# A change to a kernel

A Trainium2 kernel in raw Bass. Each change is traced through the code before it is run; then its result is given, and at the end why.

## The inputs

From the reference program:

~~~python
D_MODEL = 1024
BATCH = 1
SEQ = 512
DEPTH = 1
CHUNK = 64
HEAD_DIM = 64
N_HEADS_FOX = 8
N_HEADS_CHUNK = 8
WIDTH_FOX = N_HEADS_FOX * HEAD_DIM
WIDTH_CHUNK = N_HEADS_CHUNK * HEAD_DIM
LEFT_CHUNKS = 8
BAND_CHUNKS = LEFT_CHUNKS + 1
REL_CLIP = 128
Q_BLOCK = 128
D_FF = 2816
CONV_WIDTH = 3
LN_EPS = 1e-5
N_MOD = 6
PROJ_SIZES = (WIDTH_FOX, WIDTH_FOX, WIDTH_FOX, N_HEADS_FOX,
              WIDTH_CHUNK, WIDTH_CHUNK, WIDTH_CHUNK, D_MODEL, D_MODEL)
PROJ_COLS = sum(PROJ_SIZES)
DEPTH_2 = 2
N_MIXERS = 2
N_META = 16
N_HEADS = 16
QK_NOPE_DIM = 64
QK_ROPE_DIM = 32
QK_HEAD_DIM = QK_NOPE_DIM + QK_ROPE_DIM
V_HEAD_DIM = 64
Q_LORA_RANK = 384
KV_LORA_RANK = 256
ROPE_THETA = 10000.0
POOL_WINDOWS = (2, 4, 8, 16)
N_POOL_GROUPS = len(POOL_WINDOWS)
POOL_GROUP_DIM = D_MODEL // N_POOL_GROUPS
NORM_EPS = 1e-6
N_MLA_LAYERS = len(range(0, DEPTH_2, N_MIXERS))
N_POOL_LAYERS = DEPTH_2 - N_MLA_LAYERS
_drawn_inputs = setup_inputs
def setup_inputs(seed=0):
    out = dict(first_inputs(seed))
    for name, value in second_inputs(seed + 1).items():
        if name != "x":
            out[name + "_2"] = value
    return out
def setup_inputs(seed=0):
    import zlib
    import numpy as np
    out = dict(_drawn_inputs(seed))
    spreads = {}
    factors = {'rel_bias': 2.98, 'conv_b': 5.038, 'b_ada': 2.886, 'ffn_conv_b_2': 5.217}
    for name, (base, spread) in spreads.items():
        noise = np.random.default_rng([zlib.crc32(name.encode()), seed]).standard_normal(out[name].shape)
        drawn = base * np.exp(spread * noise) if base else spread * noise
        out[name] = __import__('jax').numpy.asarray(drawn.astype(out[name].dtype))
    for name, factor in factors.items():
        out[name] = (out[name] * factor).astype(out[name].dtype)
    return out
~~~

## The kernel

This version passes the check below. Parts that the changes do not touch are left out, as marked.

~~~python
from contextlib import ExitStack
import concourse.bass as bass
from concourse import mybir
P = 128
D = 1024
KD = D // P
S1 = 512
META = 16
S2 = S1 + META
H1 = 8
H2 = 16
FF = 2816
# ... lines 13 to 30 left out
STAGES = [
    ("qk", 4, 4), ("forget", 1, 1), ("v", 4, 2), ("merge", 12, 2), ("out", 4, 2),
    ("up_a", 4, 11), ("down_a", 12, 2),
    ("dqkv", 6, 1), ("uq", 4, 2), ("uk", 2, 1), ("uv", 2, 1), ("wo", 4, 2),
# ... lines 35 to 43 left out
BATCH = {
# ... lines 45 to 48 left out
    "uv": [(5, 0, 0), (5, 1, 3)], "wo": [(4, 3, 0)],
# ... lines 50 to 54 left out
TAILS = {"wo": (1, 4), "down_b": (1, 4), "pool": (0, 8), "down_c": (1, 4)}
# ... lines 56 to 59 left out
TAIL_N = {name: j for j, name in enumerate(TAILS)}
TAIL0 = {name: sum(n for _, n in list(TAILS.values())[:j]) for name, j in TAIL_N.items()}
def tiles_in(name, k, before=None):
    return sum(1 for n, _, p in BATCH[name][:before] for j in range(n) if (p + j) % 4 == k)
for _name, _b, _t in STAGES:
    FULL0[_name], FREE0[_name] = _f, list(_u)
    _f += sum(n - 1 for n, _, _ in BATCH[_name]) * (1 if _name in NORMS1 else TAILS.get(_name, (_t,))[0])
# ... lines 67 to 86 left out
COL2 = 512 - HALF2
HALVES = ((0, HALF2), (HALF2, S2))
FIRST = {"up_c": META - 2, "down_c": META}
POOL_LOWERS = (2, 3, 4, 5)
POOL_TILES = (((0, META), (META, P), (META + P, P)), ((HALF2, P), (HALF2 + P, P)))
BAND = P + 16
VEC, _v = {}, 0
for _name, _w in [("c", 8), ("b_ada", 48), ("ln1_g", 8), ("ln1_b", 8), ("ln2_g", 8), ("ln2_b", 8),
                  ("b_f", 1), ("qk_scale", 4), ("rel_far", 8), ("sel", 8),
                  ("mix_pre", 16), ("mix_post", 16), ("ffn_pre", 16), ("ffn_post", 16),
                  ("q_norm", 3), ("kv_norm", 2), ("pool_scale", 8), ("eps", 2),
                  ("cnt", 64), ("conv", 3 * 4 * 2 * KF)]:
    VEC[_name] = _v
    _v += _w
NVEC = _v
SET_UP = 14
# ... lines 103 to 108 stand in the diff
        def sb(name, cols, dt=F32):
            return ctx.enter_context(nc.sbuf_tensor(name, [P, cols], dt))
        def region(*tensors):
            with ExitStack() as over:
                return [over.enter_context(nc.sbuf_tensor(n, [P, c], dt)) for n, c, dt in tensors]
        def sem(name):
            return ctx.enter_context(nc.semaphore(name))
        X = sb("X", KD * S2)
        w_raw = sb("w_raw", RING * BLK)
        w_hi = sb("w_hi", RING * BLK, F32R)
        w_lo = sb("w_lo", RING * BLK, F32R)
        work = sb("work", 4 * S2)
        RS = sb("RS", S2)
        vec = sb("vec", NVEC)
        mod = sb("mod", 48)
# ... lines 124 to 136 left out
        (m_out,) = region(("m_out", KD * S2, F32))
# ... lines 138 to 174 left out
        PS = ctx.enter_context(nc.psum_tensor("PS", [P, 4, 2 * 512], F32))
# ... lines 176 to 230 left out
        ln2_ok, r02_ok, rs2_ok = halves("ln2_ok"), halves("r02_ok"), halves("rs2_ok")
        wm_ok, xh_ok, sqx_ok = halves("wm_ok"), halves("xh_ok"), halves("sqx_ok")
        th_ok, hi_ok, hh_ok = halves("th_ok"), halves("hi_ok"), halves("hh_ok")
# ... lines 234 to 239 left out
        def x1(k):
            return X[:, k * S2 + META:(k + 1) * S2]
        def ht(t, k, n=S1):
            return t[:, k * S2:k * S2 + n]
        def half(s, name=None):
            return max(HALVES[s][0], FIRST.get(name, 0)), HALVES[s][1]
        def hf(t, k, s, name=None):
            a, b = half(s, name)
            return t[:, k * S2 + a:k * S2 + b]
        def psum_half(k, s, name=None):
            a, b = half(s, name)
            return PS[:, k, COL2 + a:COL2 + b]
# ... lines 252 to 293 left out
        def wait_y1(eng, name, s, k):
            if k < 4:
                wait_out(eng, name, 0, k, 0)
            elif s == 0:
# ... lines 298 to 306 left out
        def z_tile(i, m=None):
            return z_all[:, i * D:(i + 1) * D] if m is None else z_all[:, i * D + m * P:i * D + (m + 1) * P]
# ... lines 309 to 318 left out
        def sums_at(s, c):
            return X_SUMS if (s, c) == (0, 2 * TAIL_N["pool"] + 2) else (c + 1) % 2
        def pool_ps(m, s):
            a, b = HALVES[s]
# ... lines 323 to 331 left out
        def v1(name, i):
            c = VEC[name]
            if isinstance(i, int):
                return vec[:, c + i:c + i + 1]
            return vec[:, ds(i + c, 1)]
# ... lines 337 to 341 left out
        def psum2(k):
            return PS[:, k, COL2:COL2 + S2]
# ... lines 344 to 355 left out
        def wait_half(eng, name, s, i):
# ... lines 357 to 359 left out
            elif name == "pool":
                eng.wait_ge(tail_ok[1], 6 + i + 1)
            elif m < 3:
                eng.wait_ge(tail_ok[1], {"wo": 0, "down_b": 3, "down_c": 14}[name] + m + 1)
            else:
                eng.wait_ge(w_used, BLK0[name] + 2 * NB[name] + RING)
        def wait_half_out(eng, name, s, i):
            if s == 0:
                eng.wait_ge(mo_a, TAIL0[name] + i + 1)
            else:
                bi, g = (i // 4, 0) if name == "pool" else (0, 1)
                wait_out(eng, name, bi, i % 4, g)
        def out_sem(name, bi, i):
            return free[(BATCH[name][bi][2] + i) % 4]
        class Chain:
            def __init__(self, eng, s):
                self.eng, self.s, self.base, self.k, self.g, self.per = eng, s, 0, 0, None, 0
# ... lines 377 to 379 left out
            def wait(self, back=0):
                n = self.base + self.k - back
                self.eng.wait_ge(self.s, n if self.g is None else self.g * self.per + n)
            def turn(self, g, per):
                self.base, self.k, self.g, self.per = self.base + self.k, 0, g, per
            def end(self, turns):
                assert self.k == self.per, (self.k, self.per)
                self.base, self.k, self.g = self.base + turns * self.per, 0, None
# ... lines 388 to 419 left out
        def o_psum2(par, late, sums=None):
            a, b = ((0, 256), (256, S2))[late]
            r = slice(0, P) if sums is None else slice(64 * (par ^ sums), 64 * (par ^ sums) + 64)
# ... lines 423 to 426 left out
        inv2, half2, twice2 = RS, ht(work, 2, S2), ht(work, 3, S2)
# ... lines 428 to 445 left out
        def rel_part1(t, p, par=None):
            o = (p % 2) * 512 + (par or 0) * 256
            return t[:, o:o + (512 if par is None else 256)]
# ... lines 449 to 462 left out
        def o_psum1(par=None):
            if par is not None:
# ... lines 465 to 470 left out
        def o_turned1(i=None):
            return PS[:, 3, S1:2 * S1] if i is None else PS[:, 3, S1 + i * QB:S1 + (i + 1) * QB]
# ... lines 473 to 477 left out
        def _(sp):
            for k in range(KD):
                sp.dma_start(X[:, k * S2 + META:(k + 1) * S2], xT[k]).then_inc(x_in[k], 16)
            def load_w(n, slot, at=None):
                if at is None:
                    at = n if n > BLK0["forget"] else (n + 1) % (BLK0["forget"] + 1)
                sp.wait_ge(w_lo_ok, n + 1)
                sp.dma_start(w_raw[:, slot * BLK:(slot + 1) * BLK],
                             stream[ds(at, 1)].rearrange("a p c -> p (a c)")).then_inc(w_in[slot], 16)
            def load_ada(n, slot):
                if isinstance(n, int) and n < KD:
                    pass
                elif isinstance(n, int) and n < 2 * KD:
# ... lines 491 to 494 left out
                elif isinstance(n, int) and n < 3 * KD:
# ... lines 496 to 509 left out
            sp.dma_start(X[:, :].rearrange("p (k t) -> p k t", k=KD)[:, :, 0:META],
# ... lines 511 to 538 left out
            for s in range(2):
                a, b = max(META, HALVES[s][0]), HALVES[s][1]
                for k in (0, 1, 5, 2, 3, 6, 4, 7) if s else range(KD):
                    if s and k >= LAST_DVE:
                        sp.wait_ge(pieces_ok, (3, 5, 6)[k - LAST_DVE])
                    else:
                        sp.wait_ge(xh_ok[s], TAIL_N["down_c"] * KD + k + 1)
                    sp.dma_start(yT[k][:, a - META:b - META], X[:, k * S2 + a:k * S2 + b]).then_inc(out_done, 16)
            sp.wait_ge(out_done, 2 * 16 * KD)
        @block.tensor
        def _(pe):
# ... lines 550 to 552 left out
            def spans(T, name=None):
                return [(0, S1, 0)] if T == S1 else [(*half(s, name), COL2) for s in range(2)]
# ... lines 555 to 567 left out
            def batch(name, bi, g, n, blocks, tiles, kks, cols, x, T, h_ready=None, between=None, place=None,
                      between_at=0):
                done = 0
                for bi_, b in enumerate(blocks):
# ... lines 572 to 574 left out
                    for m in range(tiles):
                        if bi_ == 0:
                            begin(name, bi, m, g)
                            if place is not None:
# ... lines 579 to 692 left out
            def attention2():
# ... lines 694 to 731 left out
                def outputs_early(p, par):
                    if p == 0 and par == 0:
                        pe.wait_ge(free[3], FREE0["wo"][3] + 1)
# ... lines 735 to 847 left out
            def half_block(name, b, s, rows, k0, x, start, stop, begin_tile=None, told=0, teller=None, h_wait=None,
# ... lines 849 to 853 left out
                for m in range(4):
                    if begin_tile is not None:
                        begin_tile(m)
                    for k in range(rows):
                        if m == 0 and h_wait is not None:
# ... lines 859 to 888 left out
            def last_pair(name, s, k0, x, h_wait, cuts=None):
                h_w, l_w, at = [], [], []
# ... lines 891 to 943 left out
            def tail1(name, x, rows, ready):
# ... lines 945 to 961 left out
                r0 = done
# ... lines 963 to 986 left out
            def head1(name, before, x, cuts=None):
                l = NORMS1[before]
                def beside(b, m):
# ... lines 990 to 993 left out
                    elif b == 1 and m == 3:
                        sums_squares(before, 1, 0, KD)
                    elif b == 2 and m == 2:
                        spread(before, 1, 2)
                    elif b == 3 and m == 0:
                        spread(before, 1, 3 if before == "out" else 4)
                    elif b == 3 and m == 1 and before == "out":
                        spread(before, 1, 4)
                for s in range(2):
# ... lines 1003 to 1008 left out
                    cut = None if cuts is None else [cuts[s]]
# ... lines 1010 to 1019 left out
                    if s:
                        last_pair(name, s, 4, x, h_wait, None if cuts is None else [cuts[s]])
            def bank_free(name, slot, s):
                wait_half_out(pe, name, s, TAILS[name][1] - 4 + slot)
            def sum_squares(name, s):
                j, n = TAIL_N[name], TAILS[name][1]
                bank_free(name, 0, s)
                if n == 4:
                    pe.wait_ge(sum4_ok, (1, 2, None, 3)[j])
                    pe.matmul(psum_half(0, s, name), ones[:, :], hf(RS, 0, s, name), start=True, stop=False)
                for m in range(n):
                    pe.wait_ge(sqm_ok[s], TAIL0[name] + m + 1)
                    last = pe.matmul(psum_half(0, s, name), ones[:, :], hf(work if n == 4 else sqx, m, s, name),
                                     start=n == 8 and m == 0, stop=m == n - 1)
                last.then_inc(sum_ok[s], 1)
            def sum_square(name, s, m):
                if m == 0:
                    bank_free(name, 0, s)
                    pe.wait_ge(sum4_ok, (1, 2, None, 3)[TAIL_N[name]])
                    pe.matmul(psum_half(0, s, name), ones[:, :], hf(RS, 0, s, name), start=True, stop=False)
                pe.wait_ge(sqm_ok[s], TAIL0[name] + m + 1)
                last = pe.matmul(psum_half(0, s, name), ones[:, :], hf(work, m, s, name), start=False, stop=m == 3)
                if m == 3:
                    last.then_inc(sum_ok[s], 1)
            def last_tiles(name, x, rows):
                nb = NB[name]
                n0 = BLK0[name] + nb
                for m in range(4):
                    for b in (nb - 2, nb - 1):
                        slot, k0 = (n0 + b) % RING, sum(rows[:b])
                        for k in range(rows[b]):
                            xh, xl = x(k0 + k)
                            last = mm3(PS[:, m, :], wtile(w_hi, slot, k, m), wtile(w_lo, slot, k, m), xh, xl,
                                       [(*half(1, name), COL2)], False, b == nb - 1 and k == rows[b] - 1)
# ... lines 1054 to 1060 left out
            def sum_x_squares(name, s, tiles=range(KD)):
                for k in tiles:
                    if k == 0:
                        bank_free(name, 1, s)
                    pe.wait_ge(sqx_ok[s], TAIL_N[name] * KD + k + 1)
                    last = pe.matmul(psum_half(1, s), ones[:, :], hf(sqx, k, s), start=k == 0, stop=k == KD - 1)
                if k == KD - 1:
                    last.then_inc(sum_ok[s], 1)
            def tail(name, x, rows):
                nb = NB[name]
                n0 = BLK0[name] + nb
                r0 = sum(rows[:nb - 4])
                def beside(b, m):
# ... lines 1074 to 1076 left out
                    if name == "wo" and (b, m) in ks:
# ... lines 1078 to 1092 left out
                for s in range(2):
                    done = r0
# ... lines 1095 to 1124 left out
            def pool_rows(i, k):
# ... lines 1126 to 1128 left out
                last = pe.matmul(PS[0:tn, z, o:o + 256], X[:, k * S2 + t0:k * S2 + t0 + tn], pool_w[:, w:w + 256],
# ... lines 1130 to 1132 left out
                elif i < 4 and k == KD - 1:
                    last.then_inc(zt_ok, 1)
            def pool_norm(s, k):
                pe.wait_ge(sqx_ok[s], TAIL_N["down_b"] * KD + k + 1)
# ... lines 1137 to 1142 left out
            def pool_tiles0():
                for k in range(KD):
                    if k % 4 == 0:
                        pe.wait_ge(w_hi_ok, BLK0["pool"] + k // 4 + 1)
                    pe.wait_ge(xh_ok[0], TAIL_N["down_b"] * KD + k + 1)
                    for i in (1, 2):
                        if k == 0:
                            bank_free("down_b", z_psum(i), 0)
                        elif k == 4:
# ... lines 1152 to 1163 left out
            def pool_tile1(i):
                z_out(pe, i - 2)
                for k in range(KD):
                    pe.wait_ge(xh_ok[1], TAIL_N["down_b"] * KD + k + 1)
                    pool_rows(i, k)
            def pool_x_squares(tiles):
                for k in tiles:
                    if k == 0:
                        pe.wait_ge(mo_a, TAIL0["pool"] + 8)
                    pe.wait_ge(sqx_ok[0], TAIL_N["pool"] * KD + k + 1)
                    last = pe.matmul(psum_half(X_SUMS, 0), ones[:, :], hf(sqx, k, 0), start=k == 0, stop=k == KD - 1)
                    if k == KD - 1:
                        last.then_inc(sum_ok[0], 1)
            def pool_square(s, m):
                pe.wait_ge(sqm_ok[s], TAIL0["pool"] + m + 1)
                last = pe.matmul(psum_half(0, s), ones[:, :], hf(sqx, m, s), start=m == 0, stop=m == 7)
                if m == 7:
                    last.then_inc(sum_ok[s], 1)
            def pool_half(s):
# ... lines 1183 to 1185 left out
                for m in range(8):
                    if s == 0 and m >= 2:
                        pe.wait_ge(mo_a, TAIL0["pool"] + m - 2 + 1)
                    elif s and m == 2:
                        pe.wait_ge(mo_a, TAIL0["pool"] + 8)
                    elif s and m >= 3:
# ... lines 1192 to 1211 left out
                    elif s:
# ... lines 1213 to 1226 left out
            pe.matmul(PS[:, 0, 512:512 + KD * META], ones[:, :], RS[:, 0:KD * META], start=True, stop=True)\
# ... lines 1228 to 1285 left out
            for k in range(3):
                pe.wait_ge(free[k], FREE0["wo"][k] + 1)
# ... lines 1288 to 1298 left out
            batch("wo", 0, 0, BLK0["wo"], range(4), 4, 2, 4, ox2, S2, (o_lo, 0), None, wo_place)
            tail("wo", ox2, (2,) * 4)
            sum_squares("wo", 1)
            head("up_b", "wo", 0, 0)
            head("up_b", "wo", 1, 0)
# ... lines 1304 to 1316 left out
        def _(gp):
# ... lines 1318 to 1435 left out
            lower_blocks(BLK0["uk"], BLK0["wo"])
            gp.wait_ge(w_lo_ok, BLK0["wo"] + RING)
# ... lines 1438 to 1443 left out
            lower_blocks(BLK0["wo"], BLK0["wo"] + 2)
            gp.wait_ge(w_lo_ok, BLK0["wo"] + 2 + RING)
            lower_qk2(0, 0)
            lower_qk2(0, 1)
            lower_blocks(BLK0["wo"] + 2, BLK0["wo"] + 4)
            lower_qk2(1, 0)
            lower_qk2(1, 1)
            with gp.Fori(1, H2 // 2 - 1) as p:
                finish_o2(p - 1, 0)
                lower_qk2(p + 1, 0)
                finish_o2(p - 1, 1)
                lower_qk2(p + 1, 1)
                lower_o2(p - 1)
            for p in (H2 // 2 - 2, H2 // 2 - 1):
                finish_o2(p, 0)
                finish_o2(p, 1)
                lower_o2(p)
            def lower_one(name, b):
# ... lines 1462 to 1468 stand in the diff
            lower_blocks(BLK0["wo"] + RING, BLK0["up_b"])
            lower_ahead("up_b")
            add_x("wo", 1)
            lower_blocks(BLK0["up_b"] + RING, BLK0["pool"])
            gp.wait_ge(w_lo_ok, BLK0["pool"] + RING)
            gp.wait_ge(w_hi_ok, BLK0["pool"] + 2)
            gp.sem_inc(w_lo_ok, 2)
            lower_pieces("up_c", 0, 4)
            add_x("pool", 1)
            lower_blocks(BLK0["up_c"] + 4, NBLK)
            def over_root(k):
                m = hf(m_out, k, 1, "down_c")
                gp.tensor_tensor(m, m, hf(RS, 0, 1, "down_c"), ALU.mult).then_inc(pieces_ok, 1)
            def add_last(k, n):
                gp.wait_ge(pieces_ok, n)
                x = hf(X, k, 1, "down_c")
                gp.tensor_tensor(x, x, hf(m_out, k, 1, "down_c"), ALU.add).then_inc(pieces_ok, 1)
            gp.wait_ge(rs2_ok[1], 7)
# ... lines 1487 to 1493 left out
        def _(act_):
# ... lines 1495 to 1515 left out
            def stage(name, g=0, take=None, done=0):
                b = RING + done
                for bi, (_, end, _) in enumerate(BATCH[name]):
# ... lines 1519 to 1521 left out
                    if take is not None:
# ... lines 1523 to 1526 left out
            def loop(name, turns, take=None, per=0):
                with act_.Fori(0, turns) as g:
                    chain.turn(g, per)
                    stage(name, g, None if take is None else lambda bi: take(g, bi))
# ... lines 1531 to 1546 left out
            def deviation(n, T, eps, bank=0, t=None):
                ln, r0 = t if t is not None else (ht(work, 2, T), ht(work, 3, T))
                act_.wait_ge(n_sq_used, cnt_["sq"])
                cnt_["ln"] += 1
                act_.activation(ln, psumT(bank, T), ACT.Ln, bias=v1("eps", eps), scale=1.0 / (n * P)).then_inc(n_ln, 1)
                act_.wait_ge(n_ln, cnt_["ln"])
                act_.activation(r0, ln, ACT.Exp, scale=-0.5).then_inc(n_r0, 1)
            def take_first(name):
# ... lines 1555 to 1557 left out
                def take(_):
                    for m in range(4):
                        wait_tile(act_, name, 0, m)
                        tile = full_row(m_out, m, name)
                        copy(tile, PS[:, m, COL2 + FIRST.get(name, 0):COL2 + S2]).then_inc(out_sem(name, 0, m), 1)
# ... lines 1563 to 1579 left out
            def take_half(name, s, tiles=range(4)):
                if s == 0:
                    act_.wait_ge(sum4_ok, cnt_["four"])
                for i in tiles:
                    wait_half(act_, name, s, i)
                    act_.activation(hf(work, i, s, name), psum_half(i, s, name), ACT.Square).then_inc(sqm_ok[s], 1)
                    gain = v1("ffn_post", KD + 4 + i) if s and name == "down_c" and 4 + i >= LAST_DVE else 1.0
                    copy(hf(m_out, i + 4, s, name), psum_half(i, s, name), gain).then_inc(free[i] if s else mo_a, 1)
            def root(s, c, name=None):
                act_.wait_ge(sum_ok[s], c)
                act_.activation(hf(work, 2, s, name), psum_half(sums_at(s, c), s, name), ACT.Ln, bias=v1("eps", 1),
                                scale=1.0 / D).then_inc(ln2_ok[s], 1)
                act_.wait_ge(ln2_ok[s], c)
                act_.activation(hf(work, 3, s, name), hf(work, 2, s, name), ACT.Exp, scale=-0.5)\
                    .then_inc(r02_ok[s], 1)
            def square_x(name, s, tiles=range(KD)):
                for k in tiles:
                    act_.wait_ge(xh_ok[s], TAIL_N[name] * KD + k + 1)
                    act_.activation(hf(sqx, k, s), hf(X, k, s), ACT.Square).then_inc(sqx_ok[s], 1)
            def round_h(s, base, k):
                act_.wait_ge(th_ok[s], base + k + 1)
                copy(hf(H_hi, k, s), hf(work, k % 2, s)).then_inc(hi_ok[s], 1)
            def grow_pool(b):
# ... lines 1603 to 1606 left out
                for kk in range(4):
                    w = w_raw[:, slot * BLK + kk * 256:slot * BLK + (kk + 1) * 256]
                    ins = copy(pool_w[:, (4 * b + kk) * 256:(4 * b + kk + 1) * 256], w, v1("mix_pre", KD + 4 * b + kk))
# ... lines 1610 to 1617 left out
            def root_pool(s):
                act_.wait_ge(sum_ok[s], 4)
                act_.activation(zcol(s, 1), zstat(s), ACT.Ln, bias=v1("eps", 1), scale=1.0 / D).then_inc(ln2_ok[s], 1)
                act_.wait_ge(ln2_ok[s], 4)
                act_.activation(zcol(s, 2), zcol(s, 1), ACT.Exp, scale=-0.5).then_inc(r02_ok[s], 1)
            def take_z(i):
                s, tn = (0, POOL_TILES[0][i][1]) if i < 3 else (1, POOL_TILES[1][i - 3][1])
                act_.wait_ge(rs2_ok[s], 4)
# ... lines 1626 to 1629 left out
            def square_out(s, m):
                wait_half(act_, "pool", s, m)
                act_.activation(hf(sqx, m, s), pool_ps(m, s), ACT.Square, scale=v1("pool_scale", m))\
                    .then_inc(sqm_ok[s], 1)
            def take_out(m):
                copy(hf(m_out, m, 1), pool_ps(m, 1), v1("pool_scale", m)).then_inc(free[m % 4], 1)
            def split(n, T, hi, scale=None, shift=None):
                for k in range(n):
                    cnt_["t"] += 1
                    act_.wait_ge(t_ok, cnt_["t"])
                    if scale is not None:
# ... lines 1641 to 1736 left out
            def ffn(up, down, T, layer, mid0, behind_first=None, behind_up=None):
                a = FIRST.get(down, 0)
                def take(g, u, behind_taps=None):
                    act_.wait_ge(midl_ok, g * 2 + (mid0 + 1))
                    for m in range(4):
                        wait_tile(act_, up, 0, m, g)
                        c = layer * 8 * KF + 4 * m
                        act_.activation(ht(work, m, T)[:, a:], u(m)[:, a:], ACT.Identity,
                                        bias=v1("conv", g * 16 + (c + 3)), scale=v1("conv", g * 16 + (c + 2)))\
                            .then_inc(y_ok, 1)
                    if behind_taps is not None:
# ... lines 1748 to 1775 left out
            def squares1(l, s, ks=range(KD)):
                for k in ks:
                    act_.wait_ge(c1_ok, tile1(l, s, k))
                    act_.activation(h1(sqx, k, s), h1(X, k, s), ACT.Square).then_inc(sq1_ok, 1)
            def root1(l, s, second):
# ... lines 1781 to 1784 left out
                else:
                    act_.activation(col1(s, 4), stat1(s, 4), ACT.Ln, bias=v1("eps", 0), scale=1.0 / D)\
                        .then_inc(stat1_ok[s], 1)
                act_.wait_ge(stat1_ok[s], n + 1)
                ln, r0 = (12, 13) if second else (4, 5)
                act_.activation(col1(s, r0), col1(s, ln), ACT.Exp, scale=-0.5).then_inc(stat1_ok[s], 1)
            def take_row1(l, s, i):
                act_.wait_ge(row1_ok, value1(l, s, i))
                to = {2: h1(RS, 0, s), 3: gate[:, s * HALF1:(s + 1) * HALF1], 4: h1(work, 3, s)}[i]
                copy(to, spread1(i, s)).then_inc(rc1_ok, 1)
            def affine1(s, k):
                act_.wait_ge(z1_ok, tile1(1, s, k))
                x = h1(X, k, s)
                act_.activation(x, x, ACT.Identity, bias=v1("ln2_b", k), scale=v1("ln2_g", k)).then_inc(xp1_ok, 1)
# ... lines 1799 to 1856 left out
            with act_.Fori(0, 4) as g:
                for b in range(RING, 2 * RING - 1):
                    upper("qk", b, g)
                for m in range(4):
                    wait_tile(act_, "qk", 0, m, g)
                    act_.activation(QK[:, ds((g * 4 + m) * S1, S1)], psum1(m), ACT.Copy,
                                    scale=v1("qk_scale", g)).then_inc(free[m], 1)
# ... lines 1864 to 1898 left out
            def behind_first():
                grow_first()
                act_.wait_ge(meta_in, 16)
                act_.activation(RS[:, 0:KD * META].rearrange("p (k t) -> p k t", k=KD), metas(X), ACT.Square)\
                    .then_inc(meta_ok, 1)
            def behind_up():
                act_.wait_ge(meta_ok, 3)
                act_.activation(RS[:, 160:176], RS[:, 144:160], ACT.Ln).then_inc(meta_ok, 1)
                act_.wait_ge(meta_ok, 4)
                act_.activation(RS[:, 176:192], RS[:, 160:176], ACT.Exp, scale=-0.5).then_inc(meta_ok, 1)
                act_.wait_ge(meta_ok, 5 + KD)
                copy(metas(H_hi), RS[:, 256:256 + KD * META].rearrange("p (k t) -> p k t", k=KD)).then_inc(meta_ok, 1)
# ... lines 1911 to 1971 left out
            for k in range(4):
                act_.wait_ge(free[k], FREE0["wo"][k] + 1)
# ... lines 1974 to 2042 left out
            act_.wait_ge(rs2_ok[1], 7)
            copy(psum_half(1, 1, "down_c"), hf(RS, 0, 1, "down_c")).then_inc(ln2_ok[1], 1)
        @block.vector
        def _(v):
# ... lines 2047 to 2065 left out
            def norm(n, T, eps, src=None, xc=None, bank=0, t=None, read=None):
# ... lines 2067 to 2069 left out
                a, b, r0 = t if t is not None else (ht(work, 0, T), ht(work, 1, T), ht(work, 3, T))
                rs = RS[:, 0:T]
                v.wait_ge(n_ln, cnt_["r0"])
# ... lines 2073 to 2078 left out
                v.wait_ge(n_r0, cnt_["r0"])
# ... lines 2080 to 2083 left out
                v.scalar_tensor_tensor(rs, a, 1.5, r0, ALU.add, ALU.mult).then_inc(n_rs, 1)
                v.wait_ge(n_rs, cnt_["r0"])
# ... lines 2086 to 2104 left out
            def ada_part(c, g=None, ks=None):
                for k in ks if ks is not None else range(ADA_DVE if g is None else KD):
# ... lines 2107 to 2112 left out
                    w, a = ada_rows_of(c, k), ada_sum(c) if g is None else XC[:, 0:D]
                    if k == 0:
                        ins = v.tensor_scalar(a, w, cond[:, 0:1], None, ALU.mult)
                    else:
                        if g is None:
# ... lines 2118 to 2120 left out
                        to = ada_acc[:, :] if g is not None and k == KD - 1 else a
                        ins = v.scalar_tensor_tensor(to, w, cond[:, k:k + 1], a, ALU.mult, ALU.add)
                    ins.then_inc(ada_used, 1)
            def ada_out(c, part, told=None):
# ... lines 2125 to 2139 left out
                if told is not None:
# ... lines 2141 to 2156 left out
            def over_deviation(src):
                return lambda k, out: v.tensor_tensor(out, src(k), RS[:, 0:S1], ALU.mult)
            hh, hl = (lambda k: ht(H_hi, k)), (lambda k: ht(H_lo, k))
            def weigh_xc(k):
                x = ht(XC, k)
                v.scalar_tensor_tensor(x, x, modp[:, 8 + k:9 + k], RS[:, 0:S1], ALU.mult, ALU.mult).then_inc(t_ok, 1)
# ... lines 2163 to 2189 left out
            chain.done(v.tensor_reduce(lnc[:, 16:17], PS[:, 2, 512:512 + KD], AX.X, ALU.add))
# ... lines 2191 to 2210 left out
            for h in range(8):
                v.tensor_scalar(sel_bf[:, h * P:(h + 1) * P], ones[:, :], v1("sel", h), None, ALU.mult)\
                    .then_inc(set_up, 1)
            v.wait_ge(lnw_ok, 10)
            for l in range(2):
                chain.done(v.tensor_reduce(
                    lnc[:, 8 * l:8 * l + 8], PS[:, 2, 512 + 64 * l:576 + 64 * l].rearrange("p (k j) -> p j k", j=8),
                    AX.X, ALU.add))
# ... lines 2219 to 2248 left out
            def attention1():
                def far(p):
                    v.wait_ge(rel_in, 16 * (p - FOX1 + 1))
                    for par in range(2):
                        x = rel_raw[:, par * 256:(par + 1) * 256]
                        v.tensor_scalar(x, x, v1("rel_far", 2 * (p - FOX1) + par), None, ALU.subtract)\
                            .then_inc(rel_ok, 1)
                def maximum(n):
# ... lines 2257 to 2261 left out
                    v.tensor_reduce(small[:, c:c + 2], both, AX.X, ALU.max, negate=True).then_inc(nmax1_ok, 1)
# ... lines 2263 to 2296 left out
            def attention2():
                pairs, U = H2 // 2, 10
                def maximum(p, t):
# ... lines 2300 to 2302 left out
                    v.tensor_reduce(small[0:qn, t % 2:t % 2 + 1], scores2(t), AX.X, ALU.max, negate=True)\
# ... lines 2304 to 2325 left out
                def step(p, t, first, last):
# ... lines 2327 to 2329 left out
                    elif pos == 0 and par:
                        weights(p, t - 1, first)
                    elif pos == 0 and not first:
# ... lines 2333 to 2335 left out
                    elif not last:
# ... lines 2337 to 2375 left out
            def take_half1(name, part, s):
                for m in range(4):
                    wait_tail1(v, name, s, m)
                    x = h1(X, 4 + m, s)
# ... lines 2380 to 2400 left out
            def centre1(l, s, ks=range(KD)):
                for k in ks:
                    if k == 0:
                        v.wait_ge(row1_ok, value1(l, s, 0))
                    x = h1(X, k, s)
                    v.tensor_tensor(x, x, spread1(0, s), ALU.add).then_inc(c1_ok, 1)
            def gain1(s, ks=range(KD)):
                for k in ks:
# ... lines 2409 to 2412 left out
                    x = h1(X, k, s)
                    chain.done(v.scalar_tensor_tensor(x, x, v1("ln1_g", k), spread1(1, s), ALU.mult, ALU.add))
            def newton(s, r0, x, out):
                a, r0 = col1(s, 6), col1(s, r0)
                chain.done(v.scalar_tensor_tensor(a, r0, -0.5, r0, ALU.mult, ALU.mult))
# ... lines 2418 to 2420 left out
                chain.done(v.scalar_tensor_tensor(col1(s, out), a, 1.5, r0, ALU.add, ALU.mult))
# ... lines 2422 to 2454 left out
            def over1(l, s, k):
# ... lines 2456 to 2458 left out
                x = h1(X, k, s)
                v.tensor_tensor(x, x, h1(RS, 0, s), ALU.mult).then_inc(z1_ok, 1)
            def make1(l, s, k):
                x, w, r = h1(X, k, s), h1(work, k % 2, s), h1(work, 3, s)
# ... lines 2463 to 2469 left out
                else:
                    v.wait_ge(xp1_ok, KD + KD * s + k + 1)
                    ins = v.scalar_tensor_tensor(w, x, v1("mix_pre", k), r, ALU.mult, ALU.mult)
# ... lines 2473 to 2514 left out
            def ffn(up, T, layer, y0, mid0, a=0):
                def body(g, psum=lambda m: psumT(m, T)):
                    for j in range(2):
                        for tap in range(2):
                            for m in (2 * j, 2 * j + 1):
                                if tap == 0:
                                    v.wait_ge(y_ok, g * 4 + (y0 + m + 1))
                                elif m == 2 * j:
# ... lines 2523 to 2526 left out
                                w = v1("conv", g * 16 + (layer * 8 * KF + 4 * m + 1 - tap))
# ... lines 2528 to 2539 left out
                if T == S1:
                    body(0, turn0)
                    add_means()
                    with v.Fori(1, 11) as g:
                        chain.turn(g, 4)
                        chain.base -= 4
# ... lines 2546 to 2553 left out
            chain.done(v.tensor_reduce(RS[:, 128:144], PS[:, 0, 512:512 + KD * META].rearrange("p (k t) -> p t k", t=META),
                                       AX.X, ALU.add))
            chain.wait()
            v.tensor_scalar(RS[:, 144:160], RS[:, 128:144], 1.0 / D, RMS_EPS, ALU.mult, ALU.add).then_inc(meta_ok, 1)
            v.wait_ge(meta_ok, 5)
            chain.done(v.scalar_tensor_tensor(RS[:, 192:208], RS[:, 176:192], -0.5, RS[:, 176:192], ALU.mult, ALU.mult))
            chain.wait()
            chain.done(v.tensor_tensor(RS[:, 192:208], RS[:, 192:208], RS[:, 144:160], ALU.mult))
            chain.wait()
            chain.done(v.scalar_tensor_tensor(RS[:, 208:224], RS[:, 192:208], 1.5, RS[:, 176:192], ALU.add, ALU.mult))
            chain.wait()
            for k in range(KD):
                v.scalar_tensor_tensor(RS[:, 256 + k * META:256 + (k + 1) * META], X[:, k * S2:k * S2 + META],
                                       v1("mix_pre", k), RS[:, 208:224], ALU.mult, ALU.mult).then_inc(meta_ok, 1)
            v.wait_ge(meta_ok, 6 + KD)
            v.tensor_tensor(metas(H_lo), RS[:, 256:256 + KD * META].rearrange("p (k t) -> p k t", k=KD),
                            metas(H_hi).bitcast(F32), ALU.subtract).then_inc(meta_ok, 1)
            take_first1("down_a", 5)
            norm1("down_a", 5)
            def scaled(src, gain, i0):
                return lambda k, out: v.scalar_tensor_tensor(out, src(k), v1(gain, i0 + k), RS[:, :],
                                                             ALU.mult, ALU.mult)
            def add_four(n4, name=None):
                v.wait_ge(sq4_ok, 4 * n4)
                w = [full_row(work, i, name) for i in range(4)]
                rs = full_row(RS, 0, name)
                chain.done(v.tensor_tensor(rs, w[0], w[1], ALU.add))
# ... lines 2581 to 2587 stand in the diff
                v.wait_ge(r02_ok[s], c)
                chain.done(v.scalar_tensor_tensor(a_, r0, -0.5, r0, ALU.mult, ALU.mult))
# ... lines 2590 to 2596 stand in the diff
                if TAILS[name][1] == 8 or k >= 4:
                    wait_half_out(v, name, s, k if TAILS[name][1] == 8 else k - 4)
                if k >= 2:
# ... lines 2600 to 2605 stand in the diff
                    if k < KD:
                        weigh(name, s, gain, i0, k)
                    if k:
                        v.wait_ge(wm_ok[s], j * KD + k)
                        x = hf(X, k - 1, s, name)
# ... lines 2611 to 2620 stand in the diff
                v.tensor_tensor(hf(H_lo, k, s), hf(work, k % 2, s), hf(H_hi, k, s).bitcast(F32), ALU.subtract)\
# ... lines 2622 to 2641 stand in the diff
                        make_h(1, base, p0, k)
                    if k:
                        lower_h(1, base, h0, k - 1)
            def make_bands():
                wide = BAND + 16
                def ones_of(i):
                    return ht(work, i // 3)[:, i % 3 * wide:(i % 3 + 1) * wide]
                def cut_of(g):
                    o = 2 * wide + 16 * g
                    return ht(work, 1)[:, o:o + 16]
                v.wait_ge(midl_ok, 2 * KF + 1)
                chain.done(v.memset(ht(work, 0)[:, 0:3 * wide], 0.0))
                chain.done(v.memset(ht(work, 1)[:, 0:2 * wide], 0.0))
                chain.wait()
                chain.done(v.tensor_copy(ones_of(0)[:, 16:16 + P], ident[:, :]))
# ... lines 2657 to 2672 left out
            def root_pool(s):
# ... lines 2674 to 2676 left out
                a, r0 = zcol(s, 3), zcol(s, 2)
                chain.done(v.scalar_tensor_tensor(a, r0, -0.5, r0, ALU.mult, ALU.mult))
# ... lines 2679 to 2681 left out
                v.scalar_tensor_tensor(zcol(s, 4), a, 1.5, r0, ALU.add, ALU.mult).then_inc(rs2_ok[s], 1)
                v.wait_ge(rs2_ok[s], 4)
# ... lines 2684 to 2698 left out
            def take_out(m, s=0):
                v.wait_ge(sqm_ok[s], TAIL0["pool"] + m + 1)
                v.tensor_scalar(hf(m_out, m, s), pool_ps(m, s), v1("pool_scale", m), None, ALU.mult)\
# ... lines 2702 to 2713 left out
            def take_uq(g, bi, j):
# ... lines 2715 to 2718 left out
                v.scalar_tensor_tensor(Q2[rows, o:o + S2], PS[rows, m, COL2:COL2 + S2], (NOPE + ROPE) ** -0.5,
# ... lines 2720 to 2766 left out
            root(0, 1)
            weigh_and_add("wo", 0, "mix_post", 0)
            before_up("wo", "mix_post", 0, 0, 0, 0)
# ... lines 2770 to 2772 left out
            root(0, 3)
            weigh_and_add("down_b", 0, "ffn_post", 0)
            root(1, 3)
# ... lines 2776 to 2782 left out
            root(0, 5)
            def other_half(k):
                if k == 2:
                    root_pool(1)
                elif k == 4:
# ... lines 2788 to 2796 left out
            def last_adds():
                name, j = "down_c", TAIL_N["down_c"]
                wait_half_out(v, name, 1, 3)
                for k in range(LAST_DVE + 1):
                    if k < LAST_DVE:
                        if k >= 2:
                            v.wait_ge(xh_ok[1], j * KD + k - 1)
                        if k == 1:
                            v.wait_ge(ln2_ok[1], 8)
                        v.scalar_tensor_tensor(psum_half(2 + k % 2, 1, name), hf(m_out, k, 1, name),
                                               v1("ffn_post", KD + k), psum_half(1, 1, name) if k else hf(RS, 0, 1, name),
                                               ALU.mult, ALU.mult)\
                            .then_inc(wm_ok[1], 1)
                    if k:
                        v.wait_ge(wm_ok[1], j * KD + k)
                        x = hf(X, k - 1, 1, name)
                        v.tensor_tensor(x, x, psum_half(2 + (k - 1) % 2, 1, name), ALU.add).then_inc(xh_ok[1], 1)
            add_four(3, "down_c")
            root(0, 7, "down_c")
            weigh_and_add("down_c", 0, "ffn_post", KD)
            root(1, 7, "down_c")
# ... lines 2818 to 2822 left out
def weight_stream(np, w):
    out = np.zeros((NSTREAM, P, BLK), np.float32)
    at = [0]
    def put(block):
        flat = block.transpose(1, 0, 2).reshape(P, -1)
        out[at[0], :, :flat.shape[1]] = flat
        at[0] += 1
    def cut(m, c0, width, kk=2):
# ... lines 2831 to 2875 left out
    assert at[0] == NBLK, (at[0], NBLK)
    return out
def vector_table(np, w):
# ... lines 2879 to 2889 left out
    for name, src in (("mix_pre", "norm_mix_pre_2"), ("mix_post", "norm_mix_post_2"),
                      ("ffn_pre", "norm_ffn_pre_2"), ("ffn_post", "norm_ffn_post_2"),
# ... lines 2892 to 2936 left out
~~~

## The check

Each version is built for the chip and then run in the instruction-level simulator with its race detector on. The run must end, and the outputs must be finite and agree with the reference within bounds. A version can fail by a data race, a semaphore race, a deadlock, NaN or inf, wrong values, a read of memory that it has not written, or a refusal by the build. The simulator fills memory that was never written with NaN and refuses most reads of bytes that still belong to an earlier tile.

## Change 1, to the kernel above

~~~diff
--- before.py
+++ after.py
@@ -103,6 +103,7 @@
 ADA_ORDER = (1, 0, 2, 3, 4, 5)
 ADA_PE = (5, 6, 7)
 ADA_DVE = KD - len(ADA_PE)
+WEIGH_ADD = 6
 LAST_DVE = 5
 def program(nc, xT, meta, stream, ada, vecs, consts, rel, rope, yT):
     with ExitStack() as ctx:
@@ -1462,7 +1463,7 @@
                 lower(BLK0[name] + b, (BLK0[name] + b) % RING)
             def add_x(name, s):
                 j = TAIL_N[name]
-                for k in range(KD):
+                for k in range(WEIGH_ADD):
                     gp.wait_ge(wm_ok[s], j * KD + k + 1)
                     x = hf(X, k, s, name)
                     gp.tensor_tensor(x, x, hf(work, k % 2, s, name), ALU.add).then_inc(xh_ok[s], 1)
@@ -2581,7 +2582,7 @@
                 chain.done(v.tensor_tensor(w[2], w[2], w[3], ALU.add))
                 chain.wait()
                 v.tensor_tensor(rs, rs, w[2], ALU.add).then_inc(sum4_ok, 1)
-            def root(s, c, name=None):
+            def root(s, c, name=None, out=None):
                 a_, b_, r0 = (hf(work, i, s, name) for i in (0, 1, 3))
                 v.wait_ge(ln2_ok[s], c)
                 chain.done(v.tensor_scalar(b_, psum_half(sums_at(s, c), s, name), 1.0 / D, RMS_EPS, ALU.mult, ALU.add))
@@ -2590,7 +2591,8 @@
                 chain.wait()
                 chain.done(v.tensor_tensor(a_, a_, b_, ALU.mult))
                 chain.wait()
-                v.scalar_tensor_tensor(hf(RS, 0, s, name), a_, 1.5, r0, ALU.add, ALU.mult).then_inc(rs2_ok[s], 1)
+                v.scalar_tensor_tensor(hf(RS, 0, s, name) if out is None else out, a_, 1.5, r0, ALU.add, ALU.mult)\
+                    .then_inc(rs2_ok[s], 1)
                 v.wait_ge(rs2_ok[s], c)
             def weigh(name, s, gain, i0, k):
                 j = TAIL_N[name]
@@ -2600,6 +2602,24 @@
                     v.wait_ge(xh_ok[s], j * KD + k - 1)
                 v.scalar_tensor_tensor(hf(work, k % 2, s, name), hf(m_out, k, s, name), v1(gain, i0 + k),
                                        hf(RS, 0, s, name), ALU.mult, ALU.mult).then_inc(wm_ok[s], 1)
+            def weigh_ps(name, gain, i0, base, k):
+                j, n = TAIL_N[name], TAILS[name][1]
+                if n == 8 or k >= 4:
+                    wait_half_out(v, name, 1, k if n == 8 else k - 4)
+                if 2 <= k < WEIGH_ADD:
+                    v.wait_ge(xh_ok[1], j * KD + k - 1)
+                elif k > WEIGH_ADD:
+                    v.wait_ge(xh_ok[1], j * KD + k)
+                else:
+                    v.wait_ge(th_ok[0], base + KD)
+                out = hf(work, k % 2, 1, name) if k < WEIGH_ADD else psum_half(2, 1, name)
+                v.scalar_tensor_tensor(out, hf(m_out, k, 1, name), v1(gain, i0 + k), psum_half(3, 1, name),
+                                       ALU.mult, ALU.mult).then_inc(wm_ok[1], 1)
+                if k >= WEIGH_ADD:
+                    v.wait_ge(wm_ok[1], j * KD + k + 1)
+                    v.wait_ge(xh_ok[1], j * KD + k)
+                    x = hf(X, k, 1, name)
+                    v.tensor_tensor(x, x, psum_half(2, 1, name), ALU.add).then_inc(xh_ok[1], 1)
             def weigh_and_add(name, s, gain, i0, between=None):
                 j = TAIL_N[name]
                 for k in range(KD + 1):
@@ -2611,10 +2631,11 @@
                         v.tensor_tensor(x, x, hf(work, (k - 1) % 2, s, name), ALU.add).then_inc(xh_ok[s], 1)
                     if between is not None:
                         between(k)
-            def make_h(s, base, i0, k):
+            def make_h(s, base, i0, k, rs=None):
                 if k >= 2:
                     v.wait_ge(hh_ok[s], base + k - 1)
-                v.scalar_tensor_tensor(hf(work, k % 2, s), hf(X, k, s), v1("ffn_pre", i0 + k), hf(RS, 0, s),
+                v.scalar_tensor_tensor(hf(work, k % 2, s), hf(X, k, s), v1("ffn_pre", i0 + k),
+                                       hf(RS, 0, s) if rs is None else rs,
                                        ALU.mult, ALU.mult).then_inc(th_ok[s], 1)
             def lower_h(s, base, h0, k):
                 v.wait_ge(hi_ok[s], h0 + k + 1)
@@ -2622,20 +2643,26 @@
                     .then_inc(hh_ok[s], 1)
             def before_up(name, gain, i0, base, h0, p0, at=2, behind_tile=None):
                 c = 2 * TAIL_N[name]
-                root(0, c + 2)
+                rs0 = None
+                if name == "wo":
+                    o = COL2 + HALVES[1][0]
+                    rs0 = PS[:, 2, o:o + HALVES[0][1]]
+                    wait_half_out(v, name, 1, 2)
+                root(0, c + 2, None, rs0)
                 for k in range(KD + 1):
                     if k < KD:
-                        make_h(0, base, p0, k)
+                        make_h(0, base, p0, k, rs0)
                     if k:
                         lower_h(0, base, h0, k - 1)
                     if k == at:
-                        root(1, c + 1)
+                        wait_half_out(v, name, 1, TAILS[name][1] - 1)
+                        root(1, c + 1, None, psum_half(3, 1))
                     if k > at:
-                        weigh(name, 1, gain, i0, k - at - 1)
+                        weigh_ps(name, gain, i0, base, k - at - 1)
                     if behind_tile is not None:
                         behind_tile(k)
                 for k in range(KD - at, KD):
-                    weigh(name, 1, gain, i0, k)
+                    weigh_ps(name, gain, i0, base, k)
                 root(1, c + 2)
                 for k in range(KD + 1):
                     if k < KD:
~~~

### Trace

1. Hunks in order.
   - `WEIGH_ADD = 6` is a new constant.
   - `add_x` on GpSimd runs 6 trips, not `KD` = 8. It touches `X` half s, `work` 0/1, `wm_ok[s]`, `xh_ok[s]`.
   - `root` gains `out`: the result goes to `hf(RS, 0, s, name)` or to a given operand, with `rs2_ok[s]` unchanged.
   - `weigh_ps` is new on VectorE. It reads `m_out` and PSUM slot 3 half 1, and writes `work` or PSUM slot 2 half 1. For k = 6, 7 it also adds into `X`. Semaphores: `xh_ok[1]`, `th_ok[0]`, `wm_ok[1]`, and what `wait_half_out` waits on.
   - `make_h` gains `rs`, which replaces RS as its last input.
   - `before_up` sends half 0's second root into PSUM slot 2 for "wo", sends `root(1, c + 1)` into `psum_half(3, 1)`, and calls `weigh_ps` instead of `weigh`.

2. Banks. `COL2 = 512 - HALF2`, and half 1 starts at `HALF2`, so `o = COL2 + HALVES[1][0]` = 512. Each slot is 1024 fp32 columns, which is two banks of 512. Half 0 occupies columns 512-HALF2 to 512 in the first bank, and half 1 starts the second. So `rs0` lies at column 512 of slot 2, with width HALF2. The later `psum_half(2, 1)` starts at the same column, so k = 6 and 7 overwrite `rs0`. Is that why a wait on `th_ok[0]` exists? Yes: `make_h` must have read `rs0` eight times first.

3. Operand legality. `root` writes fp32 PSUM from SBUF inputs. `make_h` takes `X` from SBUF and `rs0` from PSUM. `weigh_ps` takes `m_out` and PSUM slot 3, then `X` and PSUM slot 2. The Trainium skill's PSUM page allows VectorE at most one tensor input from PSUM and fp32 writes there. Each instruction has at most one such input, so this closes.

4. First write of `rs0`, for "wo": `wait_half_out(v, name, 1, 2)` becomes `wait_out(eng, "wo", 0, 2, 1)`. What it must follow is ACT's reading of slot 2 half 1. `take_half` issues the Square, then the copy with `.then_inc(free[i] if s else mo_a, 1)`, both on ScalarE in queue order. `wait_out`'s body is left out. On the printed name and arguments the write follows the copy.

   Could TensorE write that bank while `make_h` reads it? `head("up_b", "wo", 0, 0)` works on half 0 columns, which is slot 2's other bank. `sum_squares` uses slot 0 and `sum_x_squares` slot 1. No clash is seen in printed lines.

5. `root(1, c + 1, None, psum_half(3, 1))` at loop k = 2. It is preceded by `wait_half_out(v, name, 1, TAILS[name][1] - 1)`, tile 3 for "wo". Its source is `sums_at(1, 1)` = (1+1)%2 = 0, so slot 0, not slot 3. `v.wait_ge(rs2_ok[s], c)` at its end orders the result before `weigh_ps` reads it. Closed.

6. Now the waits in `weigh_ps`. The chain is:
   - `if 2 <= k < WEIGH_ADD:` wait `xh_ok[1]`, which takes k = 2, 3, 4, 5.
   - `elif k > WEIGH_ADD:` which takes k = 7.
   - `else: v.wait_ge(th_ok[0], base + KD)` which takes everything else, namely k = 0, 1 and 6.

   For k = 6 the wait matches step 2. Is it met for k = 0 and 1?

7. The call is `before_up("wo", "mix_post", 0, 0, 0, 0)`: base = 0, h0 = 0, p0 = 0, and `at` defaults to 2. Trips by hand on VectorE:
   - k = 0: `make_h(0, 0, 0, 0, rs0)`, `th_ok[0]` to 1.
   - k = 1: `make_h` 1, `th_ok[0]` to 2, then `lower_h` 0.
   - k = 2: `make_h` 2 after `hh_ok[0]` >= 1, `th_ok[0]` to 3, then `lower_h` 1, then `root(1, 1)`.
   - k = 3: `make_h` 3, `th_ok[0]` to 4, `lower_h` 2, then since 3 > 2, `weigh_ps(..., 0, 0)`.

   With k = 0 inside `weigh_ps`, the first test is n == 8 (it is 4) or k >= 4, so it is skipped. Next `2 <= 0` is false, `0 > 6` is false, and the else branch waits `th_ok[0] >= 0 + 8`.

8. Who raises `th_ok[0]` from 4 to 8? The printed increment is `make_h`'s `.then_inc(th_ok[s], 1)`, issued by VectorE. Calls 4 to 7 come at loop trips 4 to 7, behind the blocked wait in the same engine's stream. `round_h` on ScalarE only waits on it: `act_.wait_ge(th_ok[s], base + k + 1)`. Could an earlier phase have left `th_ok[0]` higher? `round_h` pairs count `base + k + 1` with tile k, and this call passes base 0, so the numbering starts from zero here. An unseen earlier increment would break that pairing. So the value stands at 4 and the wait asks for 8.

9. Does another engine free it? ScalarE rounds h tiles 0 to 3, then waits for `th_ok[0]` = 5. TensorE waits for the missing h tiles. GpSimd in `add_x("wo", 1)` waits `wm_ok[1] >= 1`, which `weigh_ps(0)` would give. None of these raises `th_ok[0]`. VectorE waits on its own later instructions, and the others wait on VectorE.

10. Would trip counts elsewhere have agreed? `add_x` gives `xh_ok[1]` 6 counts and `weigh_ps` adds those of k = 6 and 7, making 8. `wm_ok[1]` still gets 8. At k = 7 the wait `xh_ok[1] >= j*8 + 7` follows k = 6's add. `add_x("pool", 1)` also shrinks to 6; the pool call of `before_up` is left out. These places come after the stop anyway.

11. Is anything met before that wait? The writes ahead of it are `rs0` and slot 3, closed in steps 4 and 5 by their `wait_half_out` lines. A race there would need an unseen body to be wrong. The stop in step 7 holds on every schedule, because the wait and its missing increments sit in one instruction stream. The forecast is a hang: VectorE stops at `v.wait_ge(th_ok[0], base + KD)` for k = 0 of "wo".

Verdict before the run: it deadlocks (chance of passing: 3 in 100).

### Result

The version deadlocked.

~~~text
DeadlockException: Deadlock detected!
simulate(): machine quiescent with 71 timeline(s) still parked — deadlock:
  core 0 I-10513: parked on SemWait { wait: SyncWait { sync_type: semaphore, id: 222, ant_name: Some("wm_ok_b"), wait_mode: sem_ge_imm, wait_value: Some(1), wait_reg: None }, receive_overhead_ns: 35 }
  core 0 I-12417: parked on SemWait { wait: SyncWait { sync_type: semaphore, id: 224, ant_name: Some("xh_ok_b"), wait_mode: sem_ge_imm, wait_value: Some(1), wait_reg: None }, receive_overhead_ns: 8 }
[cut]
~~~

## Trying a fix

Steps 6 to 9 found this fault. GpSimd's `add_x("wo", 1)` asks `wm_ok[1]` for 1, matching `wm_ok_b` at 1; `xh_ok_b` at 1 is its consequence. The list is cut. Of the indices in the else branch only k = `WEIGH_ADD` overwrites `rs0`; k = 0 and 1 need no `th_ok[0]` wait.

~~~diff
--- before.py
+++ after.py
@@ -2611,5 +2611,5 @@
                 elif k > WEIGH_ADD:
                     v.wait_ge(xh_ok[1], j * KD + k)
-                else:
+                elif k == WEIGH_ADD:
                     v.wait_ge(th_ok[0], base + KD)
                 out = hf(work, k % 2, 1, name) if k < WEIGH_ADD else psum_half(2, 1, name)
~~~

With `at` = 2, k = 6 runs after the loop, so all eight `make_h` calls precede its `th_ok[0]` wait. Calls 0 and 1 proceed as the old `weigh` did. GpSimd's six adds and VectorE's two still bring `xh_ok[1]` to eight. The remaining risk is a race or a second stop over PSUM slots 2 and 3 in left-out users, including the pool call; the printed orders show none, so a pass is likely. Chance of passing: 83 in 100.

The patched version passed the check.

The run confirms that guarding only k = 6 lets the program finish with correct outputs; the patched version was not run on a chip. The patch cures the fault and keeps the whole change: it removes an impossible wait from k = 0 and 1 and leaves the guard of `rs0`. It gives up nothing, and no other printed ladder needs mending. The move into PSUM and the six-trip `add_x` were checked only together.

## Why change 1 failed

The deciding rule is code order: an engine cannot pass a wait whose increments stand behind it in its own stream. The Trainium skill's hang guide lists unsatisfiable semaphore waits as a cause. Before the change, `before_up` called `weigh`, whose waits never named `th_ok[0]`, so nothing there depended on later `make_h` calls. A chip would hang too (not run).

The trace in hindsight. Steps 6 to 8 decided it, and they hold. The printed part of the message does not show VectorE's wait on `th_ok[0]`; the cause rests on the code order and on the patch, which changes only that wait. Step 9's place for ScalarE is in doubt.

That place, stopped at `th_ok[0]` = 5, rested on left-out lines. The message shows an "xh_ok_b" wait for 1, whose printed ScalarE source is `square_x`, but names no engine. If that wait is ScalarE's, it stopped there instead; the forecast does not rest on this. Steps 4 and 11 leaned on the unseen body of `wait_out`. The patched version keeps those waits and the PSUM placement, so the check met no conflict there. Step 10's counts also stand in the patched version. No second fault was named.

To carry over. When a change adds a wait inside a helper called part-way through a loop, list which indices each branch of its ladder takes. For each index, count the increments already issued ahead of it on the same engine, and add those that other engines can issue without needing anything behind the wait.
